# Two-branch attention layer: stick-breaking and top-k heads, with gates and norms

A Trainium2 kernel in raw Bass, and a series of changes to it. Each change is traced through the code, then its result is given.

Weights stream through two `stage` slots in strips. The scalar engine makes `w_hi`, the vector engine makes `w_lo`, and the tensor engine accumulates three products per block into `proj`. While each of sixteen chunks of eight strips runs, the compute engines also carry out the steps of one attention head: first eight stick-breaking heads, then eight top-k heads. A head stages `qh`, `kh` and `v_t`, works in the four `attn` banks, is gated in `og`, and is stored to DRAM by the gpsimd queue. The branch products, the output projection, the residual and the final norm follow. Semaphore counts, computed from the chunk and head indices, order everything, because many buffers share bytes of the `work` region.

## The inputs

The reference program's inputs, by name, type and shape:

~~~text
x: float32 [1, 512, 2048]
norm_gain: float32 [1, 2048]
w_in: float32 [1, 2048, 13392]
w_branch_sb: float32 [1, 1024, 2048]
w_branch_sa: float32 [1, 1024, 2048]
w_out: float32 [1, 2048, 2048]
final_norm_gain: float32 [2048]
~~~

## The kernel

This version passes the check below. Parts that the changes do not touch are left out, as marked.

~~~python
from contextlib import ExitStack
import concourse.bass as bass
from concourse import mybir
D_MODEL, SEQ = 2048, 512
HEADS, HD = 8, 128
IDX_HEADS, IDX_DIM = 16, 64
TOPK = min(256, SEQ // 4)
EPS = 1e-6
P = 128
QT = SEQ // P
KT = D_MODEL // P
CW = 512
NS = KT // 2
RING = 4
LEAD = 2
BIG = 1e30
HIDDEN, TAKEN = -3.0e38, -3.4e38
COL_SB = 0
COL_QIX = 8 * HEADS * HD
COL_KIX = COL_QIX + IDX_HEADS * IDX_DIM
KW = IDX_DIM + IDX_HEADS
COL_GATE = COL_KIX + KW
C_QIX, C_SB, C_SA, C_GATE, C_BRANCH, C_OUT, C_END = 0, 2, 10, 18, 26, 30, 34
WK = [SEQ - P * i for i in range(QT)]
OK = [sum(WK[:i]) for i in range(QT)]
WQ = [P * (i + 1) for i in range(QT)]
OQ = [sum(WQ[:i]) for i in range(QT)]
TRI = sum(WK)
SMALL = 1024
def build(nc, x, norm_gain, w_in, w_branch_sb, w_branch_sa, w_out, final_gain, out):
    F, R, I = mybir.dt.float32, mybir.dt.float32r, mybir.dt.int32
    ALU, ACT, AX = mybir.AluOpType, mybir.ActivationFunctionType, mybir.AxisListType
    ds = bass.ds
    place = {}
    def at(name, shape, dt, offset):
        return nc.alloc_sbuf_tensor_at(name, [P] + shape, dt, offset=offset)
    top = [(nc.sbuf_base + 31) // 32 * 32]
    def region(name, size):
        place[name] = top[0]
        top[0] += size
        return place[name]
    TILE = 4 * SEQ
# ... lines 43 to 66 left out
    qh, ql, kh, kl, vh, vl = [at(n, [SEQ], R, work + i * TILE)
                              for i, n in enumerate(["qh", "ql", "kh", "kl", "vh", "vl"])]
    x_hi = at("x_hi", [TRI], R, work + 6 * TILE)
    p_sa = at("p_sa", [TRI], F, work + 6 * TILE)
    x_lo = at("x_lo", [TRI], R, work + 6 * TILE + 4 * TRI)
    w2 = work + 6 * TILE + 8 * TRI
    full = at("full", [2, SEQ], F, w2)
    eb = at("eb", [2, SEQ], F, w2 + 2 * TILE)
    v_t = at("v_t", [SEQ], F, w2 + 3 * TILE)
    og = at("og", [SEQ], F, w2 + 4 * TILE)
    gain = at("gain", [D_MODEL], F, work)
    junk = at("junk", [D_MODEL], F, work + 4 * TILE)
    kix_hi = at("kix_hi", [SEQ], R, work)
    kix_lo = at("kix_lo", [SEQ], R, work + TILE)
    kw_t = at("kw_t", [SEQ], F, work + 2 * TILE)
    relu = at("relu", [2, SEQ], F, work + 8 * TILE)
    score = at("score", [2, SEQ], F, work + 10 * TILE)
    dist_i = at("dist_i", [TRI], I, work + 3 * TILE)
    o_in = at("o_in", [HEADS, SEQ], F, work)
    mix = at("mix", [QT, SEQ], F, work + 8 * TILE)
    mix_sa = at("mix_sa", [SEQ], F, work + 12 * TILE)
    fgain = at("fgain", [D_MODEL], F, work)
    junk2 = at("junk2", [QT, CW], F, work + 4 * TILE)
    far = at("far", [TRI], F, place["far"])
    ident = at("ident", [P], F, place["const"])
# ... lines 92 to 110 left out
    proj = [nc.alloc_psum_tensor(f"proj{i}", [P, CW], F) for i in range(4)]
    attn = [nc.alloc_psum_tensor(f"attn{i}", [P, CW], F) for i in range(4)]
    o_dram = nc.dram_tensor("o_scratch", (2 * HEADS, P, SEQ), F, kind="Internal").ap()
    win = w_in[0].rearrange("(t p) e -> p t e", p=P)
    wsb = w_branch_sb[0].rearrange("(t p) e -> p t e", p=P)
    wsa = w_branch_sa[0].rearrange("(t p) e -> p t e", p=P)
    wout = w_out[0].rearrange("(t p) e -> p t e", p=P)
    x_rows = x[0].rearrange("(i p) d -> i p d", p=P)
    out_rows = out[0].rearrange("(i p) d -> i p d", p=P)
    def sem(name):
        return nc.alloc_semaphore(name)
    strip_loaded = [sem("strip_loaded0"), sem("strip_loaded1")]
    strip_hi, strip_lo, strip_used = sem("strip_hi"), sem("strip_lo"), sem("strip_used")
    proj_done, proj_free = sem("proj_done"), sem("proj_free")
    x_loaded = [sem(f"x_loaded{i}") for i in range(QT)]
    gain_loaded, ixw_loaded, consts, masks = sem("gain_loaded"), sem("ixw_loaded"), sem("consts"), sem("masks")
    sumsq, norm_step, rooted, xn_ready = sem("sumsq"), sem("norm_step"), sem("rooted"), sem("xn_ready")
    xt_done, u_hi_ready, u_lo_ready = sem("xt_done"), sem("u_hi_ready"), sem("u_lo_ready")
    ixw_hi_ready, ixw_lo_ready, kw_done, kw_copied = sem("ixw_hi_ready"), sem("ixw_lo_ready"), sem("kw_done"), sem("kw_copied")
    kix_hi_ready, kix_lo_ready, kix_both = sem("kix_hi_ready"), sem("kix_lo_ready"), sem("kix_both")
    wix_turned, wix_ready, dist_ready, far_ready = sem("wix_turned"), sem("wix_ready"), sem("dist_ready"), sem("far_ready")
    qix_hi_ready = sem("qix_hi_ready")
    dots_done, relu_ready, relu_used, pick_step = sem("dots_done"), sem("relu_ready"), sem("relu_used"), sem("pick_step")
    v_staged, qk_hi, qk_lo = sem("v_staged"), sem("qk_hi"), sem("qk_lo")
    v_turned, v_hi, v_lo = sem("v_turned"), sem("v_hi"), sem("v_lo")
    z_done, e_step, e_ready, sp_step, sp_ready = sem("z_done"), sem("e_step"), sem("e_ready"), sem("sp_step"), sem("sp_ready")
    sp_hi, sp_lo, c_done = sem("sp_hi"), sem("sp_lo"), sem("c_done")
    w_full, w_low, av_done = sem("w_full"), sem("w_low"), sem("av_done")
    gate_exp, silu_step, o_ready, o_stored = sem("gate_exp"), sem("silu_step"), sem("o_ready"), sem("o_stored")
    lg_ready, max_ready, p_exp, inv_ready, p_ready = sem("lg_ready"), sem("max_ready"), sem("p_exp"), sem("inv_ready"), sem("p_ready")
    pt_done, pt_hi = sem("pt_done"), sem("pt_hi")
    sig_step = sem("sig_step")
    o_loaded = [sem(f"o_loaded{i}") for i in range(4)]
    o_hi, o_lo = sem("o_hi"), sem("o_lo")
    branch_sa_done, attn_free, mix_step, mix_ready, mix_hi, mix_lo = (
        sem("branch_sa_done"), sem("attn_free"), sem("mix_step"), sem("mix_ready"), sem("mix_hi"), sem("mix_lo"))
    res_loaded, fgain_loaded, h_ready, sq_done, y_stored = (
        sem("res_loaded"), sem("fgain_loaded"), sem("h_ready"), sem("sq_done"), sem("y_stored"))
    y_ready = [sem("y_ready_even"), sem("y_ready_odd")]
    hg_ready = sem("hg_ready")
    SCALE = float(HD) ** -0.5
    def bank_done(eng, c, e, strips=NS, done=proj_done, m=None):
        if e < 3:
            eng.wait_ge(done, (c if m is None else m) * 3 + (e + 1))
        else:
            eng.wait_ge(strip_used, c * NS + strips)
    block = nc.Block()
    with block:
        @block.sync
        def _(sp):
            for i in range(QT):
                sp.dma_start(xs[:, i, :], x_rows[i]).then_inc(x_loaded[i], 16)
            sp.dma_start(ixw[:, :, :], win[:, :, COL_KIX:COL_KIX + KW]).then_inc(ixw_loaded, 16)
            def load_strip(c, s, src):
                if not (isinstance(c, int) and NS * c + s < 2):
                    sp.wait_ge(strip_lo, c * NS + (s - 1))
                sp.dma_start(stage[:, s % 2, :, :], src).then_inc(strip_loaded[s % 2], 16)
            def load_chunk(c, source, col):
                for s in range(NS):
                    load_strip(c, s, source(s)[:, :, ds(col, CW)] if not isinstance(col, int)
                               else source(s)[:, :, col:col + CW])
            def rows(w):
                return lambda s: w[:, 2 * s:2 * s + 2, :]
            def branch_rows(s):
                return (wsb if s < NS // 2 else wsa)[:, 2 * (s % (NS // 2)):2 * (s % (NS // 2)) + 2, :]
            for c in range(C_QIX, C_SB):
                load_chunk(c, rows(win), COL_QIX + CW * c)
            with sp.Fori(C_SB, C_GATE) as c:
                load_chunk(c, rows(win), c * CW - C_SB * CW)
            with sp.Fori(C_GATE, C_BRANCH) as c:
                load_chunk(c, rows(win), c * CW + (COL_GATE - C_GATE * CW))
            with sp.Fori(C_BRANCH, C_OUT) as c:
                load_chunk(c, branch_rows, c * CW - C_BRANCH * CW)
            with sp.Fori(C_OUT, C_END) as c:
                load_chunk(c, rows(wout), c * CW - C_OUT * CW)
            for i in range(QT):
                sp.wait_ge(y_ready[i % 2], i // 2 + 1)
                sp.dma_start(out_rows[i], hres[:, i, :]).then_inc(y_stored, 16)
            sp.wait_ge(y_stored, 16 * QT)
        @block.gpsimd
        def _(pool):
            g = nc.gpsimd
            pool.dma_start(gain[:, :], norm_gain[0:1, :].to_broadcast([P, D_MODEL])
                           ).then_inc(gain_loaded, 16)
            g.memset(ident[:, :], 0.0).then_inc(consts, 1)
            g.memset(before[:, :], 1.0).then_inc(consts, 1)
            g.memset(cst[:, 0, :], 0.0).then_inc(consts, 1)
            g.memset(cst[:, 1, :], -1.0).then_inc(consts, 1)
            pool.wait_ge(consts, 4)
            g.affine_select(out=ident[:, :], in_=ident[:, :], compare_op=ALU.not_equal, fill=1.0,
                            base=0, pattern=[[-1, P]], channel_multiplier=1).then_inc(masks, 1)
            g.affine_select(out=before[:, :], in_=before[:, :], compare_op=ALU.is_gt, fill=0.0,
                            base=0, pattern=[[1, P]], channel_multiplier=-1).then_inc(masks, 1)
            g.affine_select(out=cst[:, 0, :], in_=cst[:, 0, :], compare_op=ALU.is_gt, fill=-1.0,
                            base=0, pattern=[[1, P]], channel_multiplier=-1).then_inc(masks, 1)
            pool.wait_ge(u_lo_ready, 4 * QT)
            for i in range(QT):
                g.iota(dist_i[:, OQ[i]:OQ[i] + WQ[i]], pattern=[[-1, WQ[i]]], base=P * i,
                       channel_multiplier=1).then_inc(dist_ready, 1)
            pool.wait_ge(kix_lo_ready, 1)
            pool.dma_start(kix_hi[IDX_DIM:P, :], kix_hi[0:IDX_DIM, :]).then_inc(kix_both, 16)
            pool.dma_start(kix_lo[IDX_DIM:P, :], kix_lo[0:IDX_DIM, :]).then_inc(kix_both, 16)
            def head(hh, v_slot, store):
                g.tensor_copy(v_t[:, :], area[:, ds(v_slot, 1), :]).then_inc(v_staged, 1)
                pool.wait_ge(o_ready, hh + 1)
                pool.dma_start(store, og[:, :]).then_inc(o_stored, 16)
                pool.wait_ge(o_stored, hh * 16 + 16)
            pool.wait_ge(proj_free, 4 * C_SA)
            pool.wait_ge(far_ready, QT)
            with pool.Fori(0, HEADS) as n:
                head(n, n + 2 * HEADS, o_dram[ds(n, 1)].rearrange("a p s -> p (a s)"))
            pool.wait_ge(proj_free, 4 * C_GATE)
            with pool.Fori(0, 2) as a:
                with pool.Fori(0, 4) as b:
                    n = a * 4 + b
                    head(n + HEADS, b * 8 + a + 4, o_dram[ds(n + HEADS, 1)].rearrange("a p s -> p (a s)"))
            pool.wait_ge(av_done, 2 * HEADS)
            pool.wait_ge(o_stored, 16 * 2 * HEADS)
            for j in range(4):
                if j >= 2:
                    pool.wait_ge(o_lo, 4 * (j - 1))
                pool.dma_start(o_in[:, 4 * (j % 2):4 * (j % 2) + 4, :],
                               o_dram[4 * j:4 * j + 4].rearrange("a p s -> p a s")).then_inc(o_loaded[j], 16)
            pool.wait_ge(strip_used, NS * C_OUT)
            pool.dma_start(hres[:, :, :], x[0].rearrange("(i p) d -> p i d", p=P)).then_inc(res_loaded, 16)
            pool.dma_start(fgain[:, :], final_gain.rearrange("(a d) -> a d", a=1).to_broadcast([P, D_MODEL])
                           ).then_inc(fgain_loaded, 16)
        @block.scalar
        def _(act):
            A = nc.scalar.activation
            def split_hi(c, s):
                if isinstance(c, int) and NS * c + s >= NS * C_END:
                    return
                act.wait_ge(strip_loaded[s % 2], c * (16 * NS // 2) + 16 * (s // 2 + 1))
                if not (isinstance(c, int) and NS * c + s < RING):
                    act.wait_ge(strip_used, c * NS + (s - RING + 1))
                A(w_hi[:, s % RING, :, :], stage[:, s % 2, :, :], ACT.Copy).then_inc(strip_hi, 1)
            def chunk(c, steps=()):
                for s in range(NS):
                    split_hi(c, s + LEAD)
                    if s < len(steps) and steps[s]:
                        steps[s]()
            def apart():
                act.nop(nofuse=True)
            def evacuate(c, dst, func=ACT.Copy, scale=1.0):
                for e in range(4):
                    bank_done(act, c, e)
                    apart()
                    A(dst(e), proj[e][:, :], func, scale=scale).then_inc(proj_free, 1)
            def start_sq(i):
                act.wait_ge(x_loaded[i], 16)
                A(junk[:, :], xs[:, i, :], ACT.Square, accum_out=ss[:, i:i + 1]).then_inc(sumsq, 1)
            start_sq(0)
            for i in range(QT):
                act.wait_ge(norm_step, 6 * i + 1)
                A(root[:, i:i + 1], var[:, i:i + 1], ACT.Sqrt).then_inc(rooted, 1)
                if i + 1 < QT:
                    start_sq(i + 1)
                for j in range(4):
                    act.wait_ge(xt_done, 4 * i + j + 1)
                    A(u_hi[:, 4 * j:4 * j + 4, P * i:P * i + P],
                      attn[j][:, :].rearrange("p (t s) -> p t s", t=4), ACT.Copy).then_inc(u_hi_ready, 1)
                if i == 0:
                    act.wait_ge(ixw_loaded, 16)
                    A(ixw_hi[:, :, :], ixw[:, :, :], ACT.Copy).then_inc(ixw_hi_ready, 1)
                if i == 2:
                    for s in range(LEAD):
                        split_hi(0, s)
            act.wait_ge(kw_done, 1)
            A(kix_hi[0:IDX_DIM, :], proj[0][0:IDX_DIM, :], ACT.Copy).then_inc(kix_hi_ready, 1)
            A(kw_t[0:KW, :], proj[0][0:KW, :], ACT.Copy).then_inc(kw_copied, 1)
            act.wait_ge(dist_ready, QT)
            A(far[:, :], dist_i[:, :], ACT.Abs).then_inc(far_ready, 1)
            for c in range(C_QIX, C_SB):
                chunk(c)
                for e in range(4):
                    bank_done(act, c, e)
                    A(area_r[:, 16 + 4 * c + e, :], proj[e][:, :], ACT.Copy).then_inc(qix_hi_ready, 1)
            def relu_step(qi, s):
                def f():
                    for h in (2 * s, 2 * s + 1):
                        n = IDX_HEADS * (qi - 1) + h
                        act.wait_ge(dots_done, n + 1)
                        if n >= 2:
                            act.wait_ge(relu_used, n - 1)
                        A(relu[:, n % 2, 0:WQ[qi]], attn[h % 4][:, 0:WQ[qi]], ACT.Relu).then_inc(relu_ready, 1)
                return f
            for c in range(C_SB, C_SB + 4):
                qi = c - C_SB + 1
                chunk(c, [relu_step(qi, s) for s in range(NS)] if qi < QT else ())
                evacuate(c, lambda e: area[:, 4 * (c - C_SB) + e, :])
            with act.Fori(C_SB + 4, C_SA) as c:
                chunk(c)
                evacuate(c, lambda e: area[:, ds(c * 4 + (e - 4 * C_SB), 1), :])
            def stage_qk(hh, q_slot, k_slot):
                def f():
                    act.wait_ge(strip_used, hh * NS + (NS * C_SA - NS + 3))
                    apart()
                    A(qh[:, :], area[:, ds(q_slot, 1), :], ACT.Copy, scale=SCALE).then_inc(qk_hi, 1)
                    A(kh[:, :], area[:, ds(k_slot, 1), :], ACT.Copy).then_inc(qk_hi, 1)
                return f
            def v_high(hh):
                act.wait_ge(v_turned, hh + 1)
                A(vh[:, :], attn[3][:, :], ACT.Copy).then_inc(v_hi, 1)
            def gate_exp_z(hh, z_slot):
                act.wait_ge(v_staged, hh + 1)
                apart()
                A(og[:, :], area[:, ds(z_slot, 1), :], ACT.Exp, scale=-1.0).then_inc(gate_exp, 1)
            def sb_steps(n):
                def e_tile(i):
                    w = WK[i]
                    act.wait_ge(z_done, n * 4 + i + 1)
                    if i >= 2:
                        act.wait_ge(sp_ready, n * 4 + i - 1)
                    t = eb[:, i % 2, 0:w]
                    A(t, attn[i][:, 0:w], ACT.Abs).then_inc(e_step, 1)
                    act.wait_ge(e_step, n * 8 + 2 * i + 1)
                    A(t, t, ACT.Exp, scale=-1.0).then_inc(e_step, 1)
                    act.wait_ge(e_step, n * 8 + 2 * i + 2)
                    A(t, t, ACT.Ln, bias=1.0).then_inc(e_ready, 1)
                def sp_high(i):
                    act.wait_ge(sp_ready, n * 4 + i + 1)
                    A(x_hi[:, OK[i]:OK[i] + WK[i]], full[:, i % 2, 0:WK[i]], ACT.Copy).then_inc(sp_hi, 1)
                def weights(i):
                    w = WK[i]
                    if i == 0:
                        act.wait_ge(c_done, n * 4 + 4)
                    if i >= 2:
                        act.wait_ge(w_low, n * 4 + i - 1)
                    A(full[:, i % 2, 0:w], attn[i][:, 0:w], ACT.Exp).then_inc(w_full, 1)
                    A(x_hi[:, OK[i]:OK[i] + w], attn[i][:, 0:w], ACT.Exp).then_inc(w_full, 1)
                def s1():
                    v_high(n)
                    e_tile(0)
                    e_tile(1)
                def s2():
                    sp_high(0)
                    e_tile(2)
                    sp_high(1)
                def s3():
                    e_tile(3)
                    sp_high(2)
                    sp_high(3)
                def s5():
                    weights(0)
                    weights(1)
                def s6():
                    weights(2)
                    weights(3)
                return [stage_qk(n, n, n + HEADS), s1, s2, s3,
                        lambda: gate_exp_z(n, n + 3 * HEADS), s5, s6]
            with act.Fori(0, HEADS) as n:
                c = n + C_SA
                chunk(c, sb_steps(n))
                act.wait_ge(v_staged, n + 1)
                act.wait_ge(qk_lo, n * 2 + 2)
                act.wait_ge(silu_step, n * 3 + 3)
                evacuate(c, lambda e: area[:, ds(n + 8 * e, 1), :])
            def sa_steps(n, slot):
                hh = n + HEADS
                def probs(i):
                    act.wait_ge(max_ready, n * 4 + i + 1)
                    t = p_sa[:, OQ[i]:OQ[i] + WQ[i]]
                    A(t, t, ACT.Exp, bias=nmax[:, i:i + 1],
                      accum_out=psum_p[:, i:i + 1]).then_inc(p_exp, 1)
                def turned_high(i):
                    if i == 0:
                        act.wait_ge(pt_done, n * 4 + 4)
                    A(x_hi[:, OK[i]:OK[i] + WK[i]], attn[i][:, 0:WK[i]], ACT.Copy).then_inc(pt_hi, 1)
                def s2():
                    probs(0)
                    probs(1)
                def s3():
                    probs(2)
                    probs(3)
                def s5():
                    for i in range(QT):
                        turned_high(i)
                return [stage_qk(hh, slot(0), slot(1)), lambda: v_high(hh), s2, s3,
                        lambda: gate_exp_z(hh, slot(3)), s5]
            with act.Fori(0, 2) as a:
                with act.Fori(0, 4) as b:
                    n = a * 4 + b
                    chunk(n + C_GATE, sa_steps(n, lambda kind: b * 8 + a + 2 * kind))
                    act.wait_ge(v_staged, n + HEADS + 1)
                    act.wait_ge(qk_lo, n * 2 + 2 * HEADS + 2)
                    act.wait_ge(silu_step, n * 3 + 3 * HEADS + 3)
                    evacuate(n + C_GATE, lambda e: area[:, ds(b * 8 + a + 2 * e, 1), :], ACT.Exp, -1.0)
            def o_high(ts):
                def f():
                    for t in ts:
                        if t % 4 == 0:
                            act.wait_ge(o_loaded[t // 4], 16)
                        if t == 0:
                            act.wait_ge(strip_used, NS * C_BRANCH)
                        A(u_hi[:, t, :], o_in[:, t % HEADS, :], ACT.Copy).then_inc(o_hi, 1)
                return f
            def mix_high(c):
                for e in range(4):
                    d = c * 4 + (e - 4 * C_BRANCH)
                    act.wait_ge(mix_ready, d + 1)
                    apart()
                    A(area_r[:, ds(d * 2, 1), :], mix[:, e, :], ACT.Copy).then_inc(mix_hi, 1)
            o_high(range(0, 8))()
            chunk(C_BRANCH, [None, o_high(range(8, 12)), o_high(range(12, 16))])
            for e in range(4):
                act.wait_ge(mix_ready, e + 1)
                A(area_r[:, 2 * e, :], mix[:, e, :], ACT.Copy).then_inc(mix_hi, 1)
            with act.Fori(C_BRANCH + 1, C_OUT) as c:
                chunk(c)
                mix_high(c)
            def squares(c):
                m = c - C_OUT
                for i in range(QT):
                    act.wait_ge(h_ready, m * 4 + i + 1)
                    src = hres[:, i, CW * m:CW * m + CW] if isinstance(c, int) else hres[:, i, ds(m * CW, CW)]
                    acc = ssq[:, i, m:m + 1] if isinstance(c, int) else ssq[:, i, ds(m, 1)]
                    if m:
                        act.wait_ge(sq_done, m * 4 + i - 3)
                    A(junk2[:, i, :], src, ACT.Square, accum_out=acc).then_inc(sq_done, 1)
            for c in range(C_OUT, C_END):
                chunk(c)
                squares(c)
            act.wait_ge(norm_step, 6 * QT + 2)
            A(root[:, :], var[:, :], ACT.Sqrt).then_inc(rooted, 1)
            act.wait_ge(norm_step, 6 * QT + 7)
            for i in range(1, QT, 2):
                act.wait_ge(hg_ready, 4 * QT)
                A(hres[:, i, :], hres[:, i, :], ACT.Copy, scale=rstd[:, i:i + 1]).then_inc(y_ready[1], 1)
        @block.vector
        def _(dve):
            V = nc.vector
            def split_lo(c, s):
                if isinstance(c, int) and NS * c + s >= NS * C_END:
                    return
                dve.wait_ge(strip_hi, c * NS + (s + 1))
                V.tensor_tensor(w_lo[:, s % RING, :, :], stage[:, s % 2, :, :],
                                w_hi[:, s % RING, :, :].bitcast(F), ALU.subtract).then_inc(strip_lo, 1)
            def chunk(c, steps=()):
                for s in range(NS):
                    split_lo(c, s + LEAD)
                    if s < len(steps) and steps[s]:
                        steps[s]()
            def rsqrt(cols, k, first):
                def step(ins):
                    ins.then_inc(norm_step, 1)
                v_, r_, t_, y_, s_ = (t[:, cols] for t in (var, root, tmp, rinv, ss))
                step(V.tensor_scalar(v_, s_, 1.0 / D_MODEL, EPS, ALU.mult, ALU.add))
                dve.wait_ge(rooted, k)
                step(V.reciprocal(y_, r_))
                dve.wait_ge(norm_step, first + 2)
                step(V.tensor_tensor(t_, y_, y_, ALU.mult))
                dve.wait_ge(norm_step, first + 3)
                step(V.tensor_tensor(t_, t_, v_, ALU.mult))
                dve.wait_ge(norm_step, first + 4)
                step(V.tensor_scalar(t_, t_, -0.5, 1.5, ALU.mult, ALU.add))
                dve.wait_ge(norm_step, first + 5)
                step(V.tensor_tensor(rstd[:, cols], y_, t_, ALU.mult))
            for h in range(HEADS):
# ... lines 470 to 475 left out
            for i in range(QT):
                dve.wait_ge(sumsq, i + 1)
                rsqrt(slice(i, i + 1), i + 1, 6 * i)
                dve.wait_ge(norm_step, 6 * i + 6)
                V.scalar_tensor_tensor(xs[:, i, :], xs[:, i, :], rstd[:, i:i + 1], gain[:, :],
                                       ALU.mult, ALU.mult).then_inc(xn_ready, 1)
                for j in range(4):
                    dve.wait_ge(u_hi_ready, 4 * i + j + 1)
# ... lines 484 to 501 left out
            V.tensor_scalar(wix[:, :, :],
                            attn[0][:, 0:QT * KW].rearrange("p (i e) -> p i e", i=QT)[:, :, IDX_DIM:KW],
                            IDX_HEADS ** -0.5 * IDX_DIM ** -0.5, None, ALU.mult).then_inc(wix_ready, 1)
            for c in range(C_QIX, C_SB):
                chunk(c)
# ... lines 507 to 510 left out
            def score_step(qi, s):
                w = WQ[qi]
                acc = score[:, qi % 2, 0:w]
                for h in (2 * s, 2 * s + 1):
                    n = IDX_HEADS * (qi - 1) + h
                    dve.wait_ge(relu_ready, n + 1)
                    if h == 0:
                        if n == 0:
                            dve.wait_ge(wix_ready, 1)
                        V.tensor_scalar(acc, relu[:, n % 2, 0:w], wix[:, qi, h:h + 1], None,
                                        ALU.mult).then_inc(relu_used, 1)
                    else:
                        dve.wait_ge(relu_used, n)
                        V.scalar_tensor_tensor(acc, relu[:, n % 2, 0:w], wix[:, qi, h:h + 1], acc,
                                               ALU.mult, ALU.add).then_inc(relu_used, 1)
                if s == NS - 1:
                    dve.wait_ge(relu_used, IDX_HEADS * qi)
                    V.memset(score[0:P // 2, qi % 2, w - P // 2:w], HIDDEN).then_inc(pick_step, 1)
            ROUNDS = TOPK // 8
            PICK = 2 * ROUNDS + 2
# ... lines 531 to 547 left out
                    def f():
                        if qi >= 2:
                            for r in range(ROUNDS // NS):
                                pick_round(qi - 1, ROUNDS // NS * s + r)
                        if qi < QT:
                            score_step(qi, s)
# ... lines 554 to 558 left out
                def f():
                    dve.wait_ge(qk_hi, hh * 2 + 2)
                    V.scalar_tensor_tensor(ql[:, :], area[:, ds(q_slot, 1), :], SCALE, qh[:, :].bitcast(F),
                                           ALU.mult, ALU.subtract).then_inc(qk_lo, 1)
                    V.tensor_tensor(kl[:, :], area[:, ds(k_slot, 1), :], kh[:, :].bitcast(F),
                                    ALU.subtract).then_inc(qk_lo, 1)
                return f
            def v_low(hh):
                dve.wait_ge(v_hi, hh + 1)
                V.tensor_tensor(vl[:, :], attn[3][:, :], vh[:, :].bitcast(F), ALU.subtract).then_inc(v_lo, 1)
# ... lines 569 to 575 left out
            def gated(hh):
                dve.wait_ge(av_done, hh + 1)
                dve.wait_ge(silu_step, hh * 3 + 3)
                V.tensor_tensor(og[:, :], attn[0][:, :], og[:, :], ALU.mult).then_inc(o_ready, 1)
            def sb_steps(n):
                def softplus(i):
                    w = WK[i]
                    dve.wait_ge(e_ready, n * 4 + i + 1)
                    if i >= 2:
                        dve.wait_ge(sp_lo, n * 4 + i - 1)
                    V.scalar_tensor_tensor(full[:, i % 2, 0:w], attn[i][:, 0:w], 0.0, eb[:, i % 2, 0:w],
                                           ALU.max, ALU.add).then_inc(sp_step, 1)
                    dve.wait_ge(sp_step, n * 4 + i + 1)
                    t = full[:, i % 2, 0:P]
                    V.tensor_tensor(t, t, before[:, :], ALU.mult).then_inc(sp_ready, 1)
                def sp_low(i):
                    w = WK[i]
                    dve.wait_ge(sp_hi, n * 4 + i + 1)
                    V.tensor_tensor(x_lo[:, OK[i]:OK[i] + w], full[:, i % 2, 0:w],
                                    x_hi[:, OK[i]:OK[i] + w].bitcast(F), ALU.subtract).then_inc(sp_lo, 1)
                def weights_low(i):
                    w = WK[i]
                    dve.wait_ge(w_full, n * 8 + 2 * i + 2)
                    V.tensor_tensor(x_lo[:, OK[i]:OK[i] + w], full[:, i % 2, 0:w],
                                    x_hi[:, OK[i]:OK[i] + w].bitcast(F), ALU.subtract).then_inc(w_low, 1)
                def s1():
                    v_low(n)
                    softplus(0)
                    softplus(1)
                def s2():
                    sp_low(0)
                    softplus(2)
                    sp_low(1)
                def s3():
                    softplus(3)
                    sp_low(2)
                    sp_low(3)
                def s5():
                    weights_low(0)
                    weights_low(1)
                def s6():
                    weights_low(2)
                    weights_low(3)
                return [qk_low(n, n, n + HEADS), s1, s2, s3,
                        lambda: silu(n, n + 3 * HEADS), s5, s6, lambda: gated(n)]
# ... lines 621 to 632 left out
                def normalize(i):
                    dve.wait_ge(p_exp, n * 4 + i + 1)
                    V.reciprocal(pinv[:, i:i + 1], psum_p[:, i:i + 1]).then_inc(inv_ready, 1)
                    dve.wait_ge(inv_ready, n * 4 + i + 1)
                    t = p_sa[:, OQ[i]:OQ[i] + WQ[i]]
                    V.tensor_scalar(t, t, pinv[:, i:i + 1], None, ALU.mult).then_inc(p_ready, 1)
                def turned_low(i):
                    dve.wait_ge(pt_hi, n * 4 + i + 1)
                    V.tensor_tensor(x_lo[:, OK[i]:OK[i] + WK[i]], attn[i][:, 0:WK[i]],
                                    x_hi[:, OK[i]:OK[i] + WK[i]].bitcast(F), ALU.subtract).then_inc(w_low, 1)
                def s1():
                    v_low(hh)
                    logits(0)
                    logits(1)
                def s2():
                    logits(2)
                    logits(3)
                def s3():
                    normalize(0)
                    normalize(1)
                def s4():
                    normalize(2)
                    normalize(3)
                    silu(hh, slot(3))
                def s5():
                    for i in range(QT):
                        turned_low(i)
                return [qk_low(hh, slot(0), slot(1)), s1, s2, s3, s4, s5, None, lambda: gated(hh)]
            dve.wait_ge(far_ready, QT)
            with dve.Fori(0, 2) as a:
                with dve.Fori(0, 4) as b:
                    n = a * 4 + b
                    chunk(n + C_GATE, sa_steps(n, lambda kind: b * 8 + a + 2 * kind))
                    for e in range(4):
                        t = area[:, ds(b * 8 + a + 2 * e, 1), :]
                        dve.wait_ge(proj_free, n * 4 + 4 * C_GATE + e + 1)
                        V.tensor_scalar(t, t, 1.0, None, ALU.add).then_inc(sig_step, 1)
                        dve.wait_ge(sig_step, n * 8 + 2 * e + 1)
                        dve.nop(nofuse=True)
                        V.reciprocal(t, t).then_inc(sig_step, 1)
            def o_low(ts):
                def f():
                    for t in ts:
                        dve.wait_ge(o_hi, t + 1)
                        V.tensor_tensor(u_lo[:, t, :], o_in[:, t % HEADS, :], u_hi[:, t, :].bitcast(F),
                                        ALU.subtract).then_inc(o_lo, 1)
                return f
            def slot_of(c, e, lo):
                if isinstance(c, int):
                    return slice(8 * (c - C_BRANCH) + 2 * e + lo, 8 * (c - C_BRANCH) + 2 * e + lo + 1)
                return ds(c * 8 + (2 * e + lo - 8 * C_BRANCH), 1)
            def mix_sb(c):
                m = c - C_BRANCH
                def f():
                    for e in range(4):
                        bank_done(dve, c, e, strips=NS // 2)
                        V.tensor_tensor(mix[:, e, :], proj[e][:, :], area[:, slot_of(c, e, 0), :],
                                        ALU.mult).then_inc(proj_free, 1)
                return f
            def mix_both(c):
                m = c - C_BRANCH
                for e in range(4):
# ... lines 695 to 697 left out
                    V.tensor_tensor(mix_sa[:, :], attn[e][:, :], area[:, slot_of(c, e, 1), :],
                                    ALU.mult).then_inc(attn_free, 1)
                    dve.wait_ge(attn_free, m * 4 + e + 1)
                    if e == 0:
# ... lines 702 to 714 left out
            def residual(c):
                m = c - C_OUT
                sl = slice(CW * m, CW * m + CW) if isinstance(c, int) else ds(m * CW, CW)
                for i in range(QT):
                    t = hres[:, i, sl]
                    bank_done(dve, c, i)
                    V.tensor_tensor(t, proj[i][:, :], t, ALU.add).then_inc(h_ready, 1)
                for i in range(QT):
                    t = hres[:, i, sl]
                    dve.wait_ge(sq_done, m * 4 + i + 1)
                    V.tensor_tensor(t, t, fgain[:, sl], ALU.mult).then_inc(hg_ready, 1)
            for c in range(C_OUT, C_END):
                chunk(c)
                if c == C_OUT:
                    dve.wait_ge(res_loaded, 16)
                    dve.wait_ge(fgain_loaded, 16)
                residual(c)
            V.tensor_reduce(ss[:, :], ssq[:, :, :], AX.X, ALU.add).then_inc(norm_step, 1)
            dve.wait_ge(norm_step, 6 * QT + 1)
            rsqrt(slice(0, QT), QT + 1, 6 * QT + 1)
            dve.wait_ge(norm_step, 6 * QT + 7)
            dve.wait_ge(hg_ready, 4 * QT)
            for i in range(0, QT, 2):
                V.tensor_scalar(hres[:, i, :], hres[:, i, :], rstd[:, i:i + 1], None, ALU.mult
                                ).then_inc(y_ready[0], 1)
        @block.tensor
        def _(pe):
            def mm3(out_, a_hi, a_lo, b_hi, b_lo, start, stop, free=False):
                nc.tensor.matmul(out_, a_hi, b_hi, start=start, stop=False, skip_group_check=free)
                nc.tensor.matmul(out_, a_hi, b_lo, start=False, stop=False, skip_group_check=free)
                return nc.tensor.matmul(out_, a_lo, b_hi, start=False, stop=stop, skip_group_check=free)
            def strip(c, s, first, last, tokens=False, banks=proj, free_of=None, done=proj_done):
                pe.wait_ge(strip_lo, c * NS + (s + 1))
                for j in range(2):
                    t = 2 * s + j
                    for e in range(4):
                        st, en = first and j == 0, last and j == 1
# ... lines 752 to 761 left out
                        if en and e < 3:
                            m.then_inc(done, 1)
                m.then_inc(strip_used, 1)
            def chunk(c, steps=(), tokens=False, ready=None):
                def bank_free(e):
                    if tokens and not isinstance(c, int):
                        pe.wait_ge(h_ready, c * 4 + (e - 3 - 4 * C_OUT))
                    elif not (isinstance(c, int) and c == 0):
                        pe.wait_ge(proj_free, c * 4 + (e - 3))
# ... lines 771 to 779 left out
            for i in range(QT):
                pe.wait_ge(xn_ready, i + 1)
                for j in range(4):
                    if i > 0:
# ... lines 784 to 802 left out
                def f():
                    for h in (2 * s, 2 * s + 1):
                        n = IDX_HEADS * (qi - 1) + h
                        if n == 0:
                            pe.wait_ge(kix_both, 32)
                            pe.wait_ge(wix_ready, 1)
                            pe.wait_ge(proj_free, 4 * C_SB)
                        if n >= 4:
                            pe.wait_ge(relu_ready, n - 3)
                        b = IDX_DIM * (h % 2)
                        q = slice(P * qi, P * qi + P)
                        w = WQ[qi]
                        mm3(attn[h % 4][:, 0:w], area_r[b:b + IDX_DIM, 16 + h // 2, q],
                            area_r[b:b + IDX_DIM, 24 + h // 2, q],
                            kix_hi[b:b + IDX_DIM, 0:w], kix_lo[b:b + IDX_DIM, 0:w], True, True).then_inc(dots_done, 1)
# ... lines 818 to 823 left out
            def turn_v(hh):
                pe.wait_ge(v_staged, hh + 1)
                for i in range(QT):
                    m = nc.tensor.transpose(attn[3][:, P * i:P * i + P], v_t[:, P * i:P * i + P], ident[:, :])
                m.then_inc(v_turned, 1)
# ... lines 829 to 832 left out
                    v = slice(P * i, P * i + P)
                    m = mm3(attn[0][:, P * i:SEQ], vh[:, v], vl[:, v], x_hi[:, k], x_lo[:, k],
                            i == 0, i == QT - 1)
                m.then_inc(av_done, 1)
            def sb_steps(n):
                def z(i):
                    k = slice(P * i, P * i + P)
                    mm3(attn[i][:, 0:WK[i]], kh[:, k], kl[:, k], qh[:, P * i:SEQ], ql[:, P * i:SEQ],
                        True, True, True).then_inc(z_done, 1)
                def s0():
                    turn_v(n)
                    pe.wait_ge(qk_lo, n * 2 + 2)
                    for i in range(3):
                        z(i)
                def s1():
                    pe.wait_ge(v_lo, n + 1)
                    z(3)
                def s4():
                    pe.wait_ge(sp_lo, n * 4 + 4)
                    for i in range(QT):
                        for j in range(i, QT):
                            o_ = attn[i][:, P * (j - i):WK[i]]
                            a = neg_tri if i == j else neg_one
                            for part in (x_lo, x_hi):
                                nc.tensor.matmul(o_, a[:, :], part[:, OK[j]:OK[j] + WK[j]],
                                                 start=False, stop=False, skip_group_check=True)
                        nc.tensor.matmul(attn[i][:, 0:P], big_ident[:, :], neg_tri[:, :], start=False, stop=True,
                                         skip_group_check=True).then_inc(c_done, 1)
                return [s0, s1, None, None, s4, None, lambda: times_v(n)]
            pe.wait_ge(consts, 5)
            with pe.Fori(0, HEADS) as n:
                chunk(n + C_SA, sb_steps(n))
            def sa_steps(n):
                hh = n + HEADS
                def lg(i):
                    q = slice(P * i, P * i + P)
                    mm3(attn[i][:, 0:WQ[i]], qh[:, q], ql[:, q], kh[:, 0:WQ[i]], kl[:, 0:WQ[i]],
                        True, True).then_inc(z_done, 1)
                def s0():
                    turn_v(hh)
                    pe.wait_ge(qk_lo, hh * 2 + 2)
                    for i in range(3):
                        lg(i)
                def s1():
                    pe.wait_ge(v_lo, hh + 1)
                    lg(3)
                def s4():
                    pe.wait_ge(p_ready, n * 4 + 4)
                    for i in range(QT):
                        for q in range(i, QT):
                            m = nc.tensor.transpose(attn[i][:, P * (q - i):P * (q - i) + P],
                                                    p_sa[:, OQ[q] + P * i:OQ[q] + P * i + P], ident[:, :])
                        m.then_inc(pt_done, 1)
                return [s0, s1, None, None, s4, None, lambda: times_v(hh)]
# ... lines 887 to 890 left out
            def branch_chunk(c):
                m_ = c - C_BRANCH
                def sb_free(e):
                    pe.wait_ge(proj_free, c * 4 + (e - 3))
                def sa_free(e):
                    if isinstance(c, int):
                        pe.wait_ge(o_ready, 2 * HEADS)
                    else:
                        pe.wait_ge(attn_free, m_ * 4 + (e - 3))
# ... lines 900 to 913 left out
_INS = ["x", "norm_gain", "w_in", "w_branch_sb", "w_branch_sa", "w_out", "final_norm_gain"]
def kernel(**inputs):
# ... lines 916 to 921 left out
    for name in _INS:
        a = np.ascontiguousarray(inputs[name])
        arrays[f"in_{name}"] = a
        args.append(nc.dram_tensor(f"in_{name}", a.shape, mybir.dt.from_np(a.dtype), kind="ExternalInput").ap())
    args.append(nc.dram_tensor("out_h", (1, SEQ, D_MODEL), mybir.dt.float32, kind="ExternalOutput").ap())
# ... lines 927 to 930 left out
~~~

## The check

Each version is built for the chip and then run in the instruction-level simulator with its race detector on. The run must end, and the outputs must be finite and agree with the reference within bounds. A version can fail by a data race (a PSUM bank conflict among them), a semaphore race, a deadlock, NaN or inf, wrong values, a read of memory that it has not written, or a refusal by the build. The simulator fills memory that was never written with NaN and refuses most reads of bytes that still belong to an earlier tile.

## Change 1, to the kernel above

~~~diff
--- before.py
+++ after.py
@@ -211,6 +211,7 @@
             pool.dma_start(kix_hi[IDX_DIM:P, :], kix_hi[0:IDX_DIM, :]).then_inc(kix_both, 16)
             pool.dma_start(kix_lo[IDX_DIM:P, :], kix_lo[0:IDX_DIM, :]).then_inc(kix_both, 16)
             def head(hh, v_slot, store):
+                pool.wait_ge(o_ready, hh)
                 g.tensor_copy(v_t[:, :], area[:, ds(v_slot, 1), :]).then_inc(v_staged, 1)
                 pool.wait_ge(o_ready, hh + 1)
                 pool.dma_start(store, og[:, :]).then_inc(o_stored, 16)
@@ -304,7 +305,7 @@
                 evacuate(c, lambda e: area[:, ds(c * 4 + (e - 4 * C_SB), 1), :])
             def stage_qk(hh, q_slot, k_slot):
                 def f():
-                    act.wait_ge(strip_used, hh * NS + (NS * C_SA - NS + 3))
+                    act.wait_ge(z_done, hh * 4)
                     apart()
                     A(qh[:, :], area[:, ds(q_slot, 1), :], ACT.Copy, scale=SCALE).then_inc(qk_hi, 1)
                     A(kh[:, :], area[:, ds(k_slot, 1), :], ACT.Copy).then_inc(qk_hi, 1)
@@ -313,7 +314,7 @@
                 act.wait_ge(v_turned, hh + 1)
                 A(vh[:, :], attn[3][:, :], ACT.Copy).then_inc(v_hi, 1)
             def gate_exp_z(hh, z_slot):
-                act.wait_ge(v_staged, hh + 1)
+                act.wait_ge(o_stored, hh * 16)
                 apart()
                 A(og[:, :], area[:, ds(z_slot, 1), :], ACT.Exp, scale=-1.0).then_inc(gate_exp, 1)
             def sb_steps(n):
@@ -842,6 +843,7 @@
                 def s0():
                     turn_v(n)
                     pe.wait_ge(qk_lo, n * 2 + 2)
+                    pe.wait_ge(o_ready, n)
                     for i in range(3):
                         z(i)
                 def s1():
~~~

The change adds `o_ready` waits to `head` and to the tensor engine's `s0` in `sb_steps`, and makes `stage_qk` wait on `z_done` and `gate_exp_z` on `o_stored`. Two things are to be checked: whether `qh` and `kh` have no pending reader when `stage_qk` writes them, and whether every added `o_ready` wait can be met without a cycle among the engines.

Each head's four `z(i)` or `lg(i)` products read `qh` and `kh` and add 4 to `z_done`. They follow the wait on `qk_lo`, so the `qk_low` reads are over first. Head hh's own products need `qk_hi` from `stage_qk(hh)`, so `z_done` at `hh * 4` means every reader of heads 0 to hh - 1 is done. At head 0 the wait asks for 0, and the bytes belong to `kix_hi` and `kw_t`. By then the scalar engine has passed `relu_step(3, 7)`, which waits for `dots_done` of 48, all 3 * 16 dots; dot 0 itself waited for `kix_both` and `wix_ready`.

`head(hh - 1)` already waits for `o_ready` of hh before its store, so the leading wait in `head(hh)` adds nothing, and head 0 asks for 0. In `s0` of head n the producer is `gated(n - 1)`, which needs `av_done` of n and `silu_step` of 3n. Those belong to head n - 1: `times_v(n - 1)` precedes this `s0` on the tensor queue, and `silu` of that head precedes `gated(n - 1)` on the vector queue. `turn_v(n)` in the same `s0` already stands behind that count through `v_staged`. No circle closes. In `gate_exp_z(hh)` the count `hh * 16` means that the stores of heads 0 to hh - 1 have ended, since `head` keeps its closing wait, and the `v_staged` waits before `evacuate` remain.

Verdict: it passes the check.

Result: the version passed the check.

## Change 2, on top of change 1

~~~diff
--- before.py
+++ after.py
@@ -211,11 +211,9 @@
             pool.dma_start(kix_hi[IDX_DIM:P, :], kix_hi[0:IDX_DIM, :]).then_inc(kix_both, 16)
             pool.dma_start(kix_lo[IDX_DIM:P, :], kix_lo[0:IDX_DIM, :]).then_inc(kix_both, 16)
             def head(hh, v_slot, store):
-                pool.wait_ge(o_ready, hh)
                 g.tensor_copy(v_t[:, :], area[:, ds(v_slot, 1), :]).then_inc(v_staged, 1)
                 pool.wait_ge(o_ready, hh + 1)
                 pool.dma_start(store, og[:, :]).then_inc(o_stored, 16)
-                pool.wait_ge(o_stored, hh * 16 + 16)
             pool.wait_ge(proj_free, 4 * C_SA)
             pool.wait_ge(far_ready, QT)
             with pool.Fori(0, HEADS) as n:
@@ -873,6 +871,7 @@
                 def s0():
                     turn_v(hh)
                     pe.wait_ge(qk_lo, hh * 2 + 2)
+                    pe.wait_ge(o_ready, hh)
                     for i in range(3):
                         lg(i)
                 def s1():
~~~

The change removes the leading `o_ready` wait and the trailing `o_stored` wait from `head`, and adds an `o_ready` wait before the `lg` matmuls. Two things are to be checked: whether the `o_stored` wait in `gate_exp_z` covers every earlier store reading `og`, and whether all earlier users of the bytes of `v_t`, `eb` included, have finished when `tensor_copy` writes it.

Each store adds 16 to `o_stored`, and `gate_exp_z(hh)` asks for `hh * 16`. Store hh follows `o_ready` of hh + 1, from `gated(hh)`. On the vector queue that step follows `weights_low` or `turned_low`, which wait for `w_full` or `pt_hi`; the scalar engine produces those after its `o_stored` wait. So store hh cannot start before stores 0 to hh - 1 have ended, and the count covers each of them.

`eb` spans `w2 + 2 * TILE` to `w2 + 4 * TILE`, so `eb[:, 1]` is `v_t`. The copy of head hh comes after head hh - 1 waited for `o_ready` of hh. That count needs `av_done` of hh. The Trainium skill's page "TensorE: Matmul & The Clock Gate" says matmuls complete in program order, so the transposes reading `v_t` and the products of `s4` are over. In the first eight heads `s4` waited for four `sp_lo`, hence four `sp_hi`, four `sp_ready` and four `sp_step`, the last counted by the `softplus` reads of `eb`. The bytes are free.

Verdict: it passes the check.

Result: the version passed the check.

## Change 3, to the kernel above

~~~diff
--- before.py
+++ after.py
@@ -313,7 +313,7 @@
                 act.wait_ge(v_turned, hh + 1)
                 A(vh[:, :], attn[3][:, :], ACT.Copy).then_inc(v_hi, 1)
             def gate_exp_z(hh, z_slot):
-                act.wait_ge(v_staged, hh + 1)
+                act.wait_ge(o_stored, hh * 16)
                 apart()
                 A(og[:, :], area[:, ds(z_slot, 1), :], ACT.Exp, scale=-1.0).then_inc(gate_exp, 1)
             def sb_steps(n):
~~~

The change makes `gate_exp_z` wait for `o_stored` to reach `hh * 16` where it waited for `v_staged` to reach `hh + 1`. Two things are to be checked: whether every earlier access to `og` has finished when the `Exp` writes it, and whether the ordering that `v_staged` gave the scalar engine's later writes to `area` is still supplied elsewhere.

In head hh - 1, `og` is written by the `Exp`, worked on under `silu_step`, multiplied in place by `gated` and read by the store. `gated(hh - 1)` waits for `silu_step` of 3hh and then raises `o_ready` to hh; the store is issued only after that count and brings `o_stored` to `hh * 16`. `head` still ends with its own `o_stored` wait, so one store is open at a time and the count covers all four accesses. At head 0 the wait asks for 0. There `w2` is `work + 11 * TILE`, since 8 * 1280 bytes are 5 tiles, so `og` starts at 15 tiles, while `gain`, `junk`, `dist_i`, `relu` and `score` end by 12; `cst` starts at 15 tiles too, but the vector engine copies it, behind its wait for `masks` of 3, before its first `norm_step`, for which the scalar engine has waited.

The copy that `v_staged` counts reads slot n + 16 of `area` in the first loop and `b * 8 + a + 4` in the second. `evacuate` overwrites exactly that slot at e = 2. Before it stand `act.wait_ge(v_staged, n + 1)` and, in the second loop, `act.wait_ge(v_staged, n + HEADS + 1)`. The ordering of those writes is therefore still supplied.

Verdict: it passes the check.

Result: the version passed the check.

## Change 4, on top of change 1

~~~diff
--- before.py
+++ after.py
@@ -215,7 +215,6 @@
                 g.tensor_copy(v_t[:, :], area[:, ds(v_slot, 1), :]).then_inc(v_staged, 1)
                 pool.wait_ge(o_ready, hh + 1)
                 pool.dma_start(store, og[:, :]).then_inc(o_stored, 16)
-                pool.wait_ge(o_stored, hh * 16 + 16)
             pool.wait_ge(proj_free, 4 * C_SA)
             pool.wait_ge(far_ready, QT)
             with pool.Fori(0, HEADS) as n:
~~~

The change removes the `o_stored` wait that ended `head`, so the gpsimd engine goes on to the next head after issuing its store. Two things are to be checked: whether the `attn[0]` read in `gated` has finished when the next head's `lg(0)` writes that bank, and whether the store reading `og` has finished when `gate_exp_z` next writes it.

`gated(hh - 1)` reads `attn[0]` and raises `o_ready` to hh. In the top-k heads `lg(0)` writes that bank in `s0`, whose first call is `turn_v(hh)` with `pe.wait_ge(v_staged, hh + 1)`. That value comes from the copy in `head(hh)`, which stands behind `pool.wait_ge(o_ready, hh)`. For the first of these heads hh is 8: `o_ready` of 8, then `v_staged` of 9, then `lg(0)`. The removed wait was no link of this chain.

Every store adds 16 to `o_stored`, and `gate_exp_z(hh)` waits for `hh * 16` before its `Exp`. The gpsimd engine issues store hh after `o_ready` of hh + 1. `gated(hh)` gives that only after `weights_low` or `turned_low` on the same queue, which consume `w_full` or `pt_hi` made by the scalar engine behind its `o_stored` wait. Hence stores 0 to hh - 1 are complete before store hh exists, and no later store can fill the count early. Head 1's `Exp` needs the full 16 of head 0, so its reading of `og` has ended.

Verdict: it passes the check.

Result: the version passed the check.
